# A change to a kernel

A Trainium2 kernel in raw Bass. Each change is traced through the code before it is run; then its result is given, and at the end why.

## The inputs

From the reference program:

~~~python
D_MODEL = 1024
BATCH = 1
SEQ = 256
DEPTH = 2
N_A_LAYERS = DEPTH // 2
N_B_LAYERS = DEPTH - N_A_LAYERS
CONV_WIDTH = 31
FOX_HEADS = 16
FOX_HEAD_DIM = D_MODEL // FOX_HEADS
MEM_LEN = 256
MEM_HEADS = 4
MEM_HEAD_DIM = D_MODEL // MEM_HEADS
D_FF = 4 * D_MODEL
Q_BLOCK = 128
RMS_EPS = 1e-6
LN_EPS = 1e-5
DEPTH_2 = 1
GLA_HEADS = 4
GLA_DK = D_MODEL // 16
GLA_DV = D_MODEL // 8
GLA_LOWRANK = 16
GLA_TAU = 16.0
GLA_CHUNK = 64
MOBA_HEADS = 4
MOBA_DH = 128
MOBA_BLOCK = 256
MOBA_TOPK = 3
MOBA_QCHUNK = 32
NUM_BUCKETS = 32
MAX_DISTANCE = 128
MAX_EXACT = NUM_BUCKETS // 2
D_FF_2 = 2816
FFN_RES = 0.5
EPS = 1e-6
N_MOD = 9
GLA_QK_W = GLA_HEADS * GLA_DK
GLA_V_W = GLA_HEADS * GLA_DV
MOBA_W = MOBA_HEADS * MOBA_DH
IN_SIZES = (GLA_QK_W, GLA_QK_W, GLA_V_W, GLA_LOWRANK, GLA_V_W, MOBA_W, MOBA_W, MOBA_W, D_MODEL, D_MODEL)
IN_WIDTH = sum(IN_SIZES)
_drawn_inputs = setup_inputs
def setup_inputs(seed=0):
    out = dict(first_inputs(seed))
    for name, value in second_inputs(seed + 1).items():
        if name != "x":
            out[name + "_2"] = value
    return out
def setup_inputs(seed=0):
    import zlib
    import numpy as np
    out = dict(_drawn_inputs(seed))
    spreads = {}
    factors = {'norm_mix_g': 2.958,
     'norm_mem_g': 8.0,
     'norm_memsrc_g': 8.0,
     'conv_pw1_b': 7.222,
     'conv_dw_b': 3.766,
     'conv_ln_g': 2.925,
     'conv_ln_b': 8.0,
     'kv_norm_g': 5.936,
     'b_ada_2': 6.522,
     'norm_ff1_2': 7.2,
     'norm_mix_2': 4.668,
     'b_gla_lr_2': 8.0,
     'gla_norm_2': 8.0,
     'rel_bias_2': 4.323,
     'norm_ff2_2': 7.532}
    for name, (base, spread) in spreads.items():
        noise = np.random.default_rng([zlib.crc32(name.encode()), seed]).standard_normal(out[name].shape)
        drawn = base * np.exp(spread * noise) if base else spread * noise
        out[name] = __import__('jax').numpy.asarray(drawn.astype(out[name].dtype))
    for name, factor in factors.items():
        out[name] = (out[name] * factor).astype(out[name].dtype)
    return out
~~~

## The kernel

This version passes the check below. Parts that the changes do not touch are left out, as marked.

~~~python
from contextlib import ExitStack
import numpy as np
import concourse.bass as bass
from concourse import mybir
F32 = mybir.dt.float32
F32R = mybir.dt.float32r
BF16 = mybir.dt.bfloat16
ACT = mybir.ActivationFunctionType
ALU = mybir.AluOpType
AX = mybir.AxisListType
P = 128
D = 1024
T = 256
KT = D // P
PAIRS = KT // 2
TT = T // P
FF = 4096
KF = FF // P
# ... lines 19 to 30 left out
NL = len(LEVELS)
SEGMENT = KT
# ... lines 33 to 38 stand in the diff
COLUMNS = [
    ("mix0", KT), ("mix1", KT), ("memq0", KT), ("memq1", KT), ("src0", KT), ("src1", KT),
# ... lines 41 to 87 left out
OPEN = ["foxo"]
TILEWISE = [name for name in RESIDUALS if name not in OPEN]
LAST = PAIRS - 1
# ... lines 91 to 115 left out
FOLDED = ["fox", "ffa", "mixn", "ffb", "final2"]
# ... lines 117 to 154 left out
def program(nc, dram, out):
    ctx = ExitStack()
    with ctx:
        cursor = [-(-nc.sbuf_base // 32) * 32]
        def place(name, shape, dt=F32, at=None):
            size = int(np.prod(shape[1:])) * (2 if dt == BF16 else 4)
            if at is None:
                at = cursor[0]
                cursor[0] += -(-size // 32) * 32
            return nc.alloc_sbuf_tensor_at(name, shape, dt, offset=at)
        raw = place("raw", [P, RING, KT * 256])
        wsplit = place("wsplit", [P, RING, 2, KT * 256], F32R)
# ... lines 167 to 173 stand in the diff
        rstd = place("rstd", [P, T])
        var = place("var", [P, T])
        cols = place("cols", [P, NCOL])
        mod = place("mod", [P, N_MOD * KT])
        cact = place("cact", [P, D])
        ones = place("ones", [P, P])
# ... lines 180 to 194 stand in the diff
        mk0 = phased("mk0", [P, KT, T], 24)
        mv0 = phased("mv0", [P, TT, D], 32)
# ... lines 197 to 203 left out
        spill = phased("spill", [P, 2, 2 * T], 59)
# ... lines 205 to 211 stand in the diff
        fk = phased("fk", [P, KT, T], 48)
        fv = phased("fv", [P, TT, D], 56)
        fo = phased("fo", [P, 2, KT, T], 40, F32R)
# ... lines 215 to 220 stand in the diff
        mq1 = phased("mq1", [P, KT, T], 40)
        inT = phased("inT", [P, 16, T], 0)
        inV = phased("inV", [P, TT, D], 16)
# ... lines 224 to 234 left out
        lmask = phased("lmask", [P, NL + 1, P], 58.5)
# ... lines 236 to 243 stand in the diff
        def pb(name, shape):
# ... lines 245 to 252 left out
        def S(name):
            if name not in sems:
                sems[name] = ctx.enter_context(nc.semaphore(name))
            return sems[name]
# ... lines 257 to 265 left out
        def groups(eng, n_chunks, body, unroll=RING, lead=0, tail=0, begun=0):
            first = lead
            last = max(first, (n_chunks - tail) // unroll * unroll)
            if last - first < 2 * unroll:
                first = last = begun
# ... lines 271 to 288 left out
        def _(sp):
# ... lines 290 to 305 left out
            sp.dma_start(mem_h[1][:], dram["memT"]).then_inc(S("mem_loaded"), 16)
# ... lines 307 to 333 left out
        def _(pe):
# ... lines 335 to 337 left out
            def acc_free(st, a, known_a):
# ... lines 339 to 341 left out
                    pe.wait_ge(S("memory_kept"), a + (st.base - KT - 1))
# ... lines 343 to 349 stand in the diff
                return nc.tensor.matmul(dst[:, 0:T], lo_w, h[:, 0, :], start=False, stop=stop,
# ... lines 351 to 370 left out
            def split_values():
                st = STAGE["memv1"]
                for c in range(st.chunks):
                    weights_ready(st, c)
                    pe.wait_ge(S("memory_kept"), 3 * (KT // 2) + c - 1)
                    for kt in range(KT):
                        if c == 0:
                            pe.wait_ge(S("mem_lo"), kt // 2 + 1)
# ... lines 379 to 385 stand in the diff
                        if c == 0 and kt == KT // 2 - 1:
# ... lines 387 to 433 left out
            def linear(name, h, ready, after=None, steps=False, parts=False, begun=()):
# ... lines 435 to 502 left out
                def part(c, p):
# ... lines 504 to 542 left out
            def norm_sums(name, pairs=range(PAIRS), filler=0):
                q = norm_index(name)
                first = LAST - 1 if name in FOLDED else 0
# ... lines 546 to 602 left out
            def attention(name, q, k, v, prob, probT, extra, dh, ready, leads=(), between={}, values_ready={}):
# ... lines 604 to 626 left out
                def queries(kt):
                    first = P * kt if causal else 0
                    return first, T * kt - first
                def turn(h):
# ... lines 631 to 634 left out
                    for kt in range(TT):
                        first, at = queries(kt)
# ... lines 637 to 640 left out
                def values(h):
# ... lines 642 to 650 left out
                    for dt in range(max(1, dh // P)):
                        for kt in range(TT):
                            first, at = queries(kt)
# ... lines 654 to 769 left out
            def fox_values(s):
# ... lines 771 to 774 left out
                for kt in range(TT):
                    first, at = P * kt, P * kt
# ... lines 777 to 912 left out
            attention("moba", inT[:, 8:12, :], inT[:, 12:16, :],
# ... lines 914 to 916 left out
                      between={0: lambda: gate_chunk(5, 5), 1: lambda: gate_chunk(6, 6),
                               2: lambda: gate_chunk(7, 7, span=([4, 5, 6, 7], True, False)),
# ... lines 919 to 926 stand in the diff
            linear("gu2", hA, pair_ready(norm_base("ffb")))
            residual("dn2", hid, {c: [(S("gu2_lo"), c + 1)] for c in range(KF2)}, "final2")
        @block.scalar
        def _(act):
            def wait(sem, value):
                act.wait_ge(S(sem), value)
            def split_hi(st, c, known):
# ... lines 934 to 938 left out
                nc.scalar.activation(wsplit[:, slot, 0, 0:elems_of(n)], raw[:, slot, 0:elems_of(n)],
                                     ACT.Copy).then_inc(S("w_hi"), 1)
            def low(st, a, known_a, width=T):
# ... lines 942 to 979 left out
            def memory_out(name, dest, after=None):
                st = STAGE[name]
                for c in range(st.chunks):
                    n = st.base + c
                    wait("native_done" if st.native else "chunk_done", n + 1)
                    nc.scalar.activation(dest(c), acc[:, n % 2, :, 0:T], ACT.Copy).then_inc(S("memory_kept"), 1)
# ... lines 986 to 991 left out
            def norm_root(name):
# ... lines 993 to 995 left out
                if name == "ffa":
                    inverse_root("norm_root", 2 * q, stat[:, 1, :], rstd[:], 1 / D, col("eps_sq"))
                else:
                    inverse_root("norm_root", 2 * q, stat[:, 0, :], root_of(name), 1 / D, col("rms_eps"))
            def norm_hi(name, dest, which=0, shift=None, pairs=range(PAIRS)):
                nb = norm_base(name) + PAIRS * which
                for p in pairs:
# ... lines 1003 to 1009 stand in the diff
                        if single and j == 0:
                            wait("first_h", SINGLE.index(name) + 1)
# ... lines 1012 to 1018 stand in the diff
                    last.then_inc(S("norm_hi"), 1)
# ... lines 1020 to 1022 left out
            def norm(name, src, ready, dests, shift=None):
# ... lines 1024 to 1026 left out
                for i, dest in enumerate(dests):
                    norm_hi(name, dest, i, shift)
            def residual(name, norm_name, dests, shift=None):
# ... lines 1030 to 1033 left out
                def last_tiles():
                    q = norm_index(norm_name)
                    for j in range(2 if deferred else 0):
                        kt = 2 * LAST + j
                        if j == 0:
# ... lines 1039 to 1045 stand in the diff
                        if j == 0:
                            wait("x_tile", TILEWISE.index(name) + 1)
                        else:
                            for sem, value in ready(LAST):
# ... lines 1050 to 1052 left out
                        elif j == 0:
                            wait("norm_stat", stat_count(q) + LAST - 1)
                        nc.scalar.activation(aux[:, square_at(norm_name, LAST), j, :], x[:, kt, :],
# ... lines 1056 to 1078 left out
                if norm_name == "ffa":
                    wait("norm_var", norm_index("ffa") + 1)
                    inverse_root("out1_root", 0, stat[:, 0, :], aux[:, 0, 1, :], 1 / D, col("rms_eps"))
                for i, dest in enumerate(dests):
                    norm_hi(norm_name, dest, i, shift)
            def hidden_hi(name, dest):
                def post(c, known):
# ... lines 1086 to 1095 stand in the diff
                hi = hidden_hi(up, hid)
                n = STAGE[up].chunks
                linear(up, post=lambda c, known: hi(c - 1, known - 1) if known >= 1 else None,
                       flush=lambda: hi(n - 1, n - 1))
            def gated_feed_forward(gu):
                hi = hidden_hi(gu, hid)
                n = STAGE[gu].chunks
                def post(c, known):
                    if known >= 1:
                        hi(c - 1, known - 1)
# ... lines 1106 to 1110 left out
            def attention(name, scale, prob, probT, dest, leads=(), between={}):
                _, n_heads, n_groups = next(a for a in ATTENTIONS if a[0] == name)
                b, gb = head_base(name)
                per_group = n_heads // n_groups
                tiles = 2 if name.startswith("mem") else 1
                def exps(h):
                    wait("att_max", 2 * (b + h + 1))
                    if h >= 2:
                        wait("att_turn", b + h - 1)
                    for qt in range(TT):
                        at = 2 * h + qt
                        last = nc.scalar.activation(prob[:, h % 2, qt, :], score[:, h % 2, qt, :], ACT.Exp,
                                                    bias=small[:, 1, at:at + 1], scale=scale,
                                                    accum_out=small[:, 2, at:at + 1])
                    last.then_inc(S("att_exp"), 1)
                def out_hi(g):
                    wait("att_out", b + per_group * (g + 1))
                    nc.scalar.activation(dest(g * tiles, tiles), stat[:, 0:tiles, :], ACT.Copy).then_inc(S("att_hi"), 1)
                leads = list(leads) + [None] * 3
                for i in range(3):
                    if leads[i]:
                        leads[i]()
                    if i < 2:
                        exps(i)
                for h in range(n_heads):
                    wait("att_turn", b + h + 1)
                    if h >= 2:
                        wait("att_out", b + h - 1)
                    src, dst = turned[:], probT[:, h % 2, :, :]
                    if name in ("fox", "moba"):
                        used = T + P
                        src = src.rearrange("p a t -> p (a t)")[:, 0:used]
                        dst = dst.rearrange("p a t -> p (a t)")[:, 0:used]
                    nc.scalar.activation(dst, src, ACT.Copy).then_inc(S("att_turned"), 1)
                    if h + 2 < n_heads:
                        exps(h + 2)
                    if h in between:
                        between[h]()
                    if (h + 1) % per_group == 0:
# ... lines 1150 to 1156 stand in the diff
                nc.scalar.activation(za_, z, ACT.Abs).then_inc(S(sem + "_ln"), 1)
                wait(sem + "_ln", 1)
# ... lines 1159 to 1165 left out
            def memory_gain(layer, kts):
                for kt in kts:
                    if layer == 0:
                        wait("mem_scaled", kt // 2 + 1)
                    else:
                        wait("mem_h", kt + 1)
                    nc.scalar.activation(mem_h[layer][:, kt, :], mem_h[1][:, kt, :], ACT.Copy,
                                         scale=col(f"src{layer}", kt)).then_inc(S("mem_h"), 1)
# ... lines 1174 to 1192 left out
            nc.scalar.activation(ident_bf[:], ident[:], ACT.Copy).then_inc(S("ident_bf"), 1)
            def copy_biases(c):
                row = rel_rows[:, c, :]
                wait("rel_made", c + 1)
                nc.scalar.activation(row, turned[:].rearrange("p a t -> p (a t)"),
                                     ACT.Copy, scale=float(P) ** 0.5).then_inc(S("rel_copied"), 1)
# ... lines 1199 to 1223 left out
            def ln_root():
                wait("log_table", LN_TABLE)
                wait("ln_stat", 2)
# ... lines 1227 to 1233 stand in the diff
                    wait("ln_lo", p - 1)
                for j in range(2):
# ... lines 1236 to 1238 left out
                    last = nc.scalar.activation(tsum[:, p % 2, j, :], conv[:, kt, :], ACT.Identity,
# ... lines 1240 to 1248 left out
            beside = {
# ... lines 1250 to 1253 left out
                (1, 0): lambda: (ln_silu(0), ln_silu(1), ln_hi(0)),
                (1, 1): lambda: (pw2_hi(0), ln_silu(2), ln_hi(1)),
                (1, 2): lambda: (pw2_hi(1), ln_silu(3)),
                (1, 3): lambda: (ln_hi(2), ln_hi(3), pw2_hi(2), pw2_hi(3)),
            }
            memory_out("memk0", lambda c: mk0[:, 2 * c:2 * c + 2, :], copy_biases)
# ... lines 1260 to 1266 stand in the diff
            for i in range(2):
                act.wait_ge(spilled[i], 16 * KT // 2)
            residual("pw2", "memq0", [hA])
            memory_attention(0, prob0, probT0, hM)
            residual("memo0", "ff0", [hA])
            feed_forward("up0")
            residual("down0", "fox", [hA])
            norm_hi("fox", hB, 1, pairs=[0, 1])
# ... lines 1275 to 1302 left out
            def fox_turned(h):
# ... lines 1304 to 1306 left out
                nc.scalar.activation(probT1[:, h % 2, :, :].rearrange("p a t -> p (a t)")[:, 0:T + P],
                                     turned[:].rearrange("p a t -> p (a t)")[:, 0:T + P],
                                     ACT.Copy).then_inc(S("att_turned"), 1)
# ... lines 1310 to 1312 left out
            for s in range(FOX_PAIRS):
# ... lines 1314 to 1323 left out
                nc.scalar.activation(fo[:, 0, s, :], stat[:, 0, :], ACT.Copy).then_inc(S("att_hi"), 1)
# ... lines 1325 to 1335 left out
            nc.scalar.activation(gain_sq[:], gain_sq[:], ACT.Identity, bias=col("rms_eps")).then_inc(S("gain_sq"), 1)
# ... lines 1337 to 1362 left out
            def behind_mixing(stage):
                def post(c, known):
# ... lines 1365 to 1370 left out
                    elif stage == "ingates" and c == VALUES_AT:
# ... lines 1372 to 1374 left out
                        nc.scalar.activation(o_gla[:], score[:].rearrange("p a b t -> p (a b) t"),
                                             ACT.Copy).then_inc(S("gla_kept"), 1)
                        wait("gla_scores", NL + 2)
                        act.dma_start(toep[:], skewed).then_inc(S("toep_loaded"), 16)
                    elif stage == "ingates" and c == ROOT_AT:
                        wait("gla_var", 2)
                        inverse_root("gla_root", 0, tsum[:], aux[:])
                return post
            skewed = bass.AP(tensor=skew_dram.tensor, offset=P - 1,
# ... lines 1384 to 1387 left out
            for c in range(ROOT_AT):
# ... lines 1389 to 1397 stand in the diff
            hi = hidden_hi("branch", hM)
            def branch(c, known):
                wait("acc_summed", STAGE["ingates"].acc_base + c + 1)
                nc.scalar.activation(gates[:, c, :, :], gates[:, c, :, :], ACT.Sigmoid).then_inc(S("gate_ready"), 1)
                if known >= 1:
                    hi(c - 1, known - 1)
            st = STAGE["branch"]
            linear("branch", post=branch, flush=lambda: hi(KT - 1, KT - 1), late=True)
# ... lines 1406 to 1410 left out
        def _(dve):
# ... lines 1412 to 1415 left out
            def split_lo(st, c, known):
# ... lines 1417 to 1420 left out
                V.tensor_tensor(wsplit[:, slot, 1, 0:e], raw[:, slot, 0:e], wsplit[:, slot, 0, 0:e].bitcast(F32),
                                ALU.subtract).then_inc(S("w_lo"), 1)
# ... lines 1423 to 1433 left out
            def linear(name, dest=None, before=None, early=None, post=None, flush=None, width=T, straight=False,
                       steps=False, combine=None, urgent=None, split=True):
                st = STAGE[name]
                def body(c, known):
# ... lines 1438 to 1445 left out
                    elif last:
                        if known == 0 and name in DEFERRED:
                            wait("norm_lo", norm_base(DEFERRED[name]) + PAIRS)
# ... lines 1449 to 1469 left out
            def operand_h(norm_name, p, src, gain):
                if p >= 2:
                    wait("norm_lo", norm_base(norm_name) + p - 1)
                for j in range(2):
                    kt = 2 * p + j
                    last = V.tensor_scalar(tsum[:, p % 2, j, :], src[:, kt, :], gain(kt), None, ALU.mult)
# ... lines 1476 to 1483 stand in the diff
                def add(a, ka, part, scalars, op):
                    par = (st.acc_base + ka) % 2
                    halves = open_acc(st, a) if name in OPEN else acc[:, par, :, part * T:(part + 1) * T]
                    if scalars is None:
                        pair = x[:, 2 * a:2 * a + 2, :]
                        return V.tensor_tensor(pair, pair, halves, ALU.add)
                    for j in range(2):
                        kt = 2 * a + j
                        last = V.scalar_tensor_tensor(out=x[:, kt, :], in0=halves[:, j, :], scalar=scalars(kt),
                                                      in1=x[:, kt, :], op0=op, op1=ALU.add)
                    return last
                def last_tile(a, ka, j, scalars):
# ... lines 1496 to 1509 left out
                    if operand:
# ... lines 1511 to 1515 left out
                        h, dest = tsum[:, a % 2, j, :], operand[1]
                        V.tensor_scalar(h, x[:, kt, :], operand[2](kt), None,
                                        ALU.mult).then_inc(S("norm_h" if j else "tile_h"), 1)
                        for low in range(2 * j):
                            if low == 0:
# ... lines 1521 to 1528 stand in the diff
                    if a != LAST or name not in TILEWISE:
                        wait("chunk_done", (a + 1) * st.per_acc + st.base)
                    if a == LAST and name in TILEWISE:
                        if operand:
                            wait("norm_lo", norm_base(operand[0]) + LAST - 1)
                        for j in range(1 if st.per_acc > 1 else 0, 2):
                            last_tile(a, ka, j, first)
                        return
                    if name in OPEN:
                        add(a, ka, 0, first, ALU.add if bias else ALU.mult).then_inc(S("acc_summed"), 1)
                    else:
                        add(a, ka, 0, first, ALU.add if bias else ALU.mult).then_inc(S("x_half"), 1)
# ... lines 1541 to 1546 left out
                def weigh(p):
                    wait("gain_sq", 2)
                    for q in range(0 if p == 1 else p, p + 1):
                        if q >= 1:
                            wait("weighted", q)
                        for j in range(2):
# ... lines 1553 to 1555 left out
                            else:
                                last = V.scalar_tensor_tensor(out=lowp[:, j, :], in0=squares, scalar=weight,
# ... lines 1558 to 1586 left out
            def norm_scale(name):
                q = norm_index(name)
                wait("norm_root", 2 * q + 1)
                if name == "ffa":
                    V.tensor_scalar(var[:], stat[:, 1, :], 1.0 / D, RMS_EPS * RMS_EPS, ALU.mult, ALU.add).then_inc(S("norm_var"), 1)
                else:
                    V.tensor_scalar(var[:], stat[:, 0, :], 1.0 / D, RMS_EPS, ALU.mult, ALU.add).then_inc(S("norm_var"), 1)
# ... lines 1594 to 1597 left out
            def norm_apply(name, src, dest, gain, which=0, shift=None, pairs=range(PAIRS)):
# ... lines 1599 to 1608 stand in the diff
                    if p == 0 and single:
                        wait("first_hi", SINGLE.index(name) + 1)
                        lo_tile(0).then_inc(S("first_lo"), 1)
                        wait("norm_hi", nb + 1)
                        lo_tile(1).then_inc(S("norm_lo"), 1)
# ... lines 1614 to 1621 stand in the diff
                    last.then_inc(S("norm_lo"), 1)
                for p in pairs:
                    if which or p >= 2:
                        wait("norm_lo", nb + p - 1)
                    for j in range(2):
                        kt = 2 * p + j
                        last = V.scalar_tensor_tensor(out=tsum[:, p % 2, j, :], in0=src[:, kt, :], scalar=gain(kt),
# ... lines 1629 to 1642 left out
            def norm_in_place(name, sem):
                norm_scale(name)
                for p in range(PAIRS):
                    for j in range(2):
                        kt = 2 * p + j
                        last = V.scalar_tensor_tensor(out=x[:, kt, :], in0=x[:, kt, :],
# ... lines 1649 to 1651 left out
            def lo_of(name, dest, pair):
                def lo(c, known):
# ... lines 1654 to 1664 stand in the diff
                st = STAGE[up]
                lo = lo_of(up, hid, True)
                def square(c, known):
                    par = (st.acc_base + known) % 2
                    t = tsum[:, par, :, :]
                    wait("acc_summed", c + (st.acc_base + 1))
                    V.scalar_tensor_tensor(out=t, in0=t, scalar=0.0, in1=t, op0=ALU.max, op1=ALU.mult).then_inc(S(f"{up}_r"), 1)
                linear(up, early=lambda c, known: lo(c - 1, known - 1) if known >= 1 else None, post=square,
                       flush=lambda: lo(st.chunks - 1, st.chunks - 1))
                add_to_x(down)
            def gated_feed_forward(gu, dn, gain, ahead=None, beside={}):
                st = STAGE[gu]
                lo = lo_of(gu, hid, False)
# ... lines 1678 to 1699 left out
            def attention(name, scale, prob, dest, leads=(), between={}):
                _, n_heads, n_groups = next(a for a in ATTENTIONS if a[0] == name)
                b, gb = head_base(name)
                per_group = n_heads // n_groups
                tiles = 2 if name.startswith("mem") else 1
                def largest(h):
                    wait("att_scores", b + h + 1)
                    V.tensor_reduce(small[:, 0, 2 * h:2 * h + 2], score[:, h % 2, :, :], AX.X, ALU.max).then_inc(S("att_max"), 1)
                    wait("att_max", 2 * (b + h) + 1)
                    V.tensor_scalar(small[:, 1, 2 * h:2 * h + 2], small[:, 0, 2 * h:2 * h + 2], -scale, None,
                                    ALU.mult).then_inc(S("att_max"), 1)
                def normalise(h):
                    wait("att_exp", b + h + 1)
                    V.reciprocal(small[:, 3, 2 * h:2 * h + 2], small[:, 2, 2 * h:2 * h + 2]).then_inc(S("att_inv"), 1)
                    wait("att_inv", b + h + 1)
                    V.tensor_tensor(prob[:, h % 2, :, :], prob[:, h % 2, :, :],
                                    small[:, 3, 2 * h:2 * h + 2].unsqueeze(2).to_broadcast([P, TT, T]),
                                    ALU.mult).then_inc(S("att_prob"), 1)
                def out_lo(g):
                    wait("att_hi", gb + g + 1)
                    V.tensor_tensor(dest(1, g * tiles, tiles), stat[:, 0:tiles, :],
                                    dest(0, g * tiles, tiles).bitcast(F32), ALU.subtract).then_inc(S("att_lo"), 1)
                leads = list(leads) + [None] * 3
                for i in range(2):
                    if leads[i]:
                        leads[i]()
                    largest(i)
                normalise(0)
                if leads[2]:
                    leads[2]()
                for h in range(n_heads):
                    if h + 1 < n_heads:
                        normalise(h + 1)
                    if h + 2 < n_heads:
                        largest(h + 2)
                    if h in between:
                        between[h]()
# ... lines 1737 to 1743 stand in the diff
                          leads=[lambda: (chunk(0, 0), chunk(1, 1)), lambda: chunk(2, 2), lambda: chunk(3, 3)])
# ... lines 1745 to 1799 left out
            for c in range(KT):
                expand(c)
                if c == 5:
                    norm_scale("mem")
                    for p in range(PAIRS):
                        m = mem_h[1][:, 2 * p:2 * p + 2, :]
                        V.tensor_tensor(m, m, spread(mu[:], 2), ALU.mult).then_inc(S("mem_scaled"), 1)
            conv_taps(KT * TAPS, KT)
            def ln_fold(into, first, second, done):
                V.tensor_tensor(tsum[:, into, :, :], first, second, ALU.add).then_inc(S("ln_folded"), 1)
# ... lines 1810 to 1812 left out
            ln_fold(1, conv[:, 4:6, :], conv[:, 6:8, :], 2)
# ... lines 1814 to 1821 stand in the diff
            wait("ln_mean", 1)
            for p in range(PAIRS):
                c2 = conv[:, 2 * p:2 * p + 2, :]
                V.tensor_tensor(c2, c2, spread(mu[:], 2), ALU.subtract).then_inc(S("ln_centred"), 1)
# ... lines 1826 to 1830 left out
            ln_fold(0, tsum[:, 0, :, :], tsum[:, 1, :, :], LN_SQUARES)
            split_lo(STAGE["memv1"], 2, 2)
            wait("ln_root", 1)
            V.tensor_scalar(var[:], stat[:, 0, :], 1.0 / D, LN_EPS, ALU.mult, ALU.add).then_inc(S("ln_var"), 1)
            wait("ln_var", 1)
            wait("ln_root", 2)
            wait("ln_centred", PAIRS)
# ... lines 1838 to 1845 stand in the diff
                                ALU.mult).then_inc(S("ln_r"), 1)
# ... lines 1847 to 1852 left out
            ln_lo(0)
# ... lines 1854 to 1888 left out
            V.scalar_tensor_tensor(out=small[:, 3, :], in0=small[:, 0, :], scalar=0.0, in1=small[:, 1, :],
                                   op0=ALU.min, op1=ALU.subtract).then_inc(S("logf_ready"), 1)
# ... lines 1891 to 1896 left out
            V.tensor_tensor(negc[0:HEADS, :], turned[0:HEADS, 0, :], negc_part[0:HEADS, 0, :],
                            ALU.subtract).then_inc(S("negc_rest"), 1)
# ... lines 1899 to 1901 left out
            V.tensor_tensor(negc_part[0:HEADS, 2, :], negc[0:HEADS, :], negc_part[0:HEADS, 1, :],
                            ALU.subtract).then_inc(S("negc_ready"), 1)
# ... lines 1904 to 1931 left out
            for s in range(FOX_PAIRS):
# ... lines 1933 to 1947 left out
                V.tensor_tensor(fo[:, 1, s, :], stat[:, 0, :], fo[:, 0, s, :].bitcast(F32),
                                ALU.subtract).then_inc(S("att_lo"), 1)
# ... lines 1950 to 1970 left out
            def final1_root():
                wait("out1_root", 1)
                V.tensor_scalar(aux[:, 1, 1, :], stat[:, 0, :], 1.0 / D, RMS_EPS, ALU.mult, ALU.add).then_inc(S("out1_var"), 1)
# ... lines 1974 to 1976 left out
            def final1_pair(p):
                for kt in (2 * p, 2 * p + 1):
                    last = V.scalar_tensor_tensor(out=x[:, kt, :], in0=x[:, kt, :], scalar=col("final1", kt),
# ... lines 1980 to 1997 left out
            def behind_incols(c, known):
# ... lines 1999 to 2001 left out
                elif c == 1:
                    wait("lr_z_ln", 3)
                    V.scalar_tensor_tensor(out=loga[:], in0=loga[:], scalar=0.0, in1=za[:],
                                           op0=ALU.min, op1=ALU.subtract).then_inc(S("loga_ready"), 1)
# ... lines 2006 to 2055 left out
            def gla_gate():
                wait("gla_kept", 1)
                V.tensor_tensor(of, of, auxf, ALU.mult).then_inc(S("gla_norm"), 1)
                wait("gla_norm", 1)
                V.scalar_tensor_tensor(out=of, in0=of, scalar=col("gla"), in1=inT[:, 4:8, :].rearrange("p a t -> p (a t)"),
# ... lines 2061 to 2070 stand in the diff
                               2: gla_gate, 3: lambda: (gla_lo(), gate_chunk(7, 7))})
            lo = lo_of("branch", hM, False)
            st = STAGE["branch"]
            for c in range(KT):
                par = (st.acc_base + c) % 2
                t = tsum[:, par, :, :]
# ... lines 2077 to 2110 left out
        def _(pool):
# ... lines 2112 to 2114 left out
            wait("norm_lo", norm_base("fox") + PAIRS)
# ... lines 2116 to 2130 left out
    before = (i[:, None] <= i[None, :]).astype(np.float32)
# ... lines 2132 to 2191 left out
    for layer in range(2):
# ... lines 2193 to 2237 left out
~~~

## The check

Each version is built for the chip and then run in the instruction-level simulator with its race detector on. The run must end, and the outputs must be finite and agree with the reference within bounds. A version can fail by a data race, a semaphore race, a deadlock, NaN or inf, wrong values, a read of memory that it has not written, or a refusal by the build. The simulator fills memory that was never written with NaN and refuses most reads of bytes that still belong to an earlier tile.

## Change 1, to the kernel above

~~~diff
--- before.py
+++ after.py
@@ -33,6 +33,8 @@
 N_MOD = 9
 HALF = D // 2
 SKEW = 512
+LOW_AT = T + 8
+PITCH = 2 * T + 8
 BUCKETS = 32
 MEMORY = ["memk0", "memv0", "memk1", "memv1"]
 NATIVE = ["pw1", "memk0", "memv0", "memk1"]
@@ -167,7 +169,10 @@
         x = place("x", [P, KT, T])
         rel_rows = place("rel_rows", [P, G_HEADS, SKEW], at=cursor[0])
         hA_at = cursor[0]
-        hA = place("hA", [P, KT, 2 * T], F32R)
+        operand = place("operand", [P, KT, PITCH], F32R)
+        wide = operand[:]
+        hA = bass.AP(tensor=wide.tensor, offset=wide.offset,
+                     ap=[list(wide.ap[0]), [PITCH, KT], [LOW_AT, 2], [1, T]])
         tsum = place("tsum", [P, 2, 2, T])
         aux = place("aux", [P, 2, 2, T])
         lowp = place("lowp", [P, 2, T])
@@ -180,15 +185,16 @@
         ident = place("ident", [P, P])
         ident_bf = place("ident_bf", [P, P], BF16)
         mask_bf = place("mask_bf", [P, 2 * P], BF16)
-        ones_bf = place("ones_bf", [P, P], BF16)
         small = place("small", [P, 4, TT * HEADS])
         ada_w = place("ada_w", [P, 2, HALF])
         region = cursor[0]
         KB = 1024
         def phased(name, shape, kb, dt=F32):
             return place(name, shape, dt, at=region + int(kb * KB))
-        hid = phased("hid", [P, KF, 2 * T], 0, F32R)
-        hM = phased("hM", [P, KT, 2 * T], 0, F32R)
+        def halves(t):
+            return t[:].rearrange("p k (s t) -> p k s t", s=2)
+        hid = halves(phased("hid", [P, KF, 2 * T], 0, F32R))
+        hM = halves(phased("hM", [P, KT, 2 * T], 0, F32R))
         pw1_h = place("pw1_h", [P, KT, T], at=hA_at)
         gain_sq = place("gain_sq", [P, KT, P], at=hA_at)
         mem_h = [phased("mem_h0", [P, KT, T], 0), phased("mem_h1", [P, KT, T], 16)]
@@ -205,7 +211,7 @@
         mq0 = phased("mq0", [P, KT, T], 40)
         prob0 = phased("prob0", [P, 2, TT, T], 49)
         probT0 = phased("probT0", [P, 2, TT, T], 53)
-        hB = phased("hB", [P, KT, 2 * T], 0, F32R)
+        hB = halves(phased("hB", [P, KT, 2 * T], 0, F32R))
         mk1 = phased("mk1", [P, KT, T], 24)
         mv1 = phased("mv1", [P, KT // 2, TT, T], 32)
         fq = phased("fq", [P, KT, T], 40)
@@ -215,6 +221,7 @@
         negc_row = phased("negc_row", [P, FOX_PAIRS, T], 24, BF16)
         tri = phased("tri", [P, TT, T], 32)
         negc = phased("negc", [P, T], 34)
+        ones_bf = phased("ones_bf", [P, P], 37, BF16)
         negc_part = phased("negc_part", [P, 3, T], 35, BF16)
         prob1 = phased("prob1", [P, 2, TT, T], 16)
         probT1 = phased("probT1", [P, 2, TT, T], 20)
@@ -236,8 +243,8 @@
         glrT = phased("glrT", [32, T], 62.5)
         o_gla = phased("o_gla", [P, G_HEADS, T], 48)
         toep = phased("toep", [P, G_HEADS, 3 * P], 42)
-        mo = phased("mo", [P, 2, D], 16, F32R)
-        gl = phased("gl", [P, 4, 2 * T], 40, F32R)
+        mo = halves(phased("mo", [P, 2, 2 * T], 16, F32R))
+        gl = halves(phased("gl", [P, 4, 2 * T], 40, F32R))
         prob2 = phased("prob2", [P, 2, TT, T], 54)
         probT2 = phased("probT2", [P, 2, TT, T], 58)
         assert region + 64 * KB <= nc.sbuf_usable_end, (region + 64 * KB, nc.sbuf_usable_end)
@@ -343,7 +350,7 @@
                 elif st.acc_base + known_a >= 2:
                     pe.wait_ge(S("acc_summed"), a + (st.acc_base - 1))
             def tile_of(hl):
-                return lambda kt: hl[:, kt, :].rearrange("p (s t) -> p s t", s=2)
+                return lambda kt: hl[:, kt, :, :]
             def block_cols(dst, w, lo_w, h, start, stop):
                 nc.tensor.matmul(dst.rearrange("p (s t) -> p s t", s=2), w, h, start=start, stop=False,
                                  skip_group_check=True)
@@ -379,7 +386,7 @@
                         w, lo_w = (wsplit[:, c, i, kt * T:(kt + 1) * T] for i in range(2))
                         for tt in range(TT):
                             dst = acc[:, c % 2, tt, 0:T]
-                            hi, lo = (hA[:, kt, i * T + tt * P:i * T + (tt + 1) * P] for i in range(2))
+                            hi, lo = (hA[:, kt, i, tt * P:(tt + 1) * P] for i in range(2))
                             nc.tensor.matmul(dst, hi, w, start=kt == 0, stop=False, skip_group_check=True)
                             nc.tensor.matmul(dst, hi, lo_w, start=False, stop=False, skip_group_check=True)
                             mm = nc.tensor.matmul(dst, lo, w, start=False, stop=kt == KT - 1, skip_group_check=True)
@@ -919,8 +926,7 @@
                                3: lambda: gate_chunk(7, 7, span=([0, 1, 2, 3], False, True))})
             gb = head_base("moba")[1]
             def branch_tile(kt):
-                hl = gl[:, kt, :] if kt < 4 else mo[:, kt - 4, 0:2 * T] if kt in (4, 5) else hA[:, kt, :]
-                return hl.rearrange("p (s t) -> p s t", s=2)
+                return gl[:, kt, :, :] if kt < 4 else mo[:, kt - 4, :, :] if kt in (4, 5) else hA[:, kt, :, :]
             linear("branch", branch_tile, {0: [(S("gla_lo"), 1)], 4: [(S("att_lo"), gb + 1)], 5: [(S("att_lo"), gb + 2)],
                                   6: [(S("att_lo"), gb + 3)], 7: [(S("att_lo"), gb + 4)]})
             residual("out", hM, {c: [(S("branch_lo"), c + 1)] for c in range(KT)}, "ffb")
@@ -1003,7 +1009,7 @@
                     single = p == 0 and which == 0 and name in SINGLE
                     if shift is None and not single:
                         wait("norm_h", nb + p + 1)
-                        nc.scalar.activation(dest[:, 2 * p:2 * p + 2, 0:T], tsum[:, p % 2, :, :],
+                        nc.scalar.activation(dest[:, 2 * p:2 * p + 2, 0, :], tsum[:, p % 2, :, :],
                                              ACT.Copy).then_inc(S("norm_hi"), 1)
                         continue
                     for j in range(2):
@@ -1012,7 +1018,7 @@
                         else:
                             wait("norm_h", nb + p + 1)
                         at = 0 if shift is None else shift + 2 * p + j
-                        last = nc.scalar.activation(dest[:, 2 * p + j, 0:T], tsum[:, p % 2, j, :], ACT.Identity,
+                        last = nc.scalar.activation(dest[:, 2 * p + j, 0, :], tsum[:, p % 2, j, :], ACT.Identity,
                                                     bias=0.0 if shift is None else mod[:, at:at + 1])
                         if single and j == 0:
                             last.then_inc(S("first_hi"), 1)
@@ -1039,7 +1045,7 @@
                             wait("tile_h", TILED_OPERANDS.index(norm_name) + 1)
                         else:
                             wait("norm_h", norm_base(norm_name) + PAIRS)
-                        nc.scalar.activation(dests[0][:, kt, 0:T], tsum[:, LAST % 2, j, :],
+                        nc.scalar.activation(dests[0][:, kt, 0, :], tsum[:, LAST % 2, j, :],
                                              ACT.Copy).then_inc(S("norm_hi" if j else "tile_hi"), 1)
                     for j in range(2):
                         kt = 2 * LAST + j
@@ -1086,10 +1092,10 @@
                     wait(f"{name}_r", c + 1)
                     par = (STAGE[name].acc_base + known) % 2
                     if dest is hid and name.startswith("up"):
-                        out_ap = hid[:].rearrange("p (c j) t -> p c j t", j=2)[:, c, :, 0:T]
+                        out_ap = hid.rearrange("p (c j) s t -> p c j s t", j=2)[:, c, :, 0, :]
                         nc.scalar.activation(out_ap, tsum[:, par, :, :], ACT.Copy).then_inc(S(f"{name}_hi"), 1)
                     else:
-                        nc.scalar.activation(dest[:, c, 0:T], tsum[:, par, 0, :],
+                        nc.scalar.activation(dest[:, c, 0, :], tsum[:, par, 0, :],
                                              ACT.Copy).then_inc(S(f"{name}_hi"), 1)
                 return post
             def feed_forward(up):
@@ -1150,7 +1156,7 @@
                         out_hi(h // per_group)
             def memory_attention(layer, prob, probT, dest):
                 chunk = linear(f"memq{layer}", steps=True)
-                attention(f"mem{layer}", 1 / 16, prob, probT, lambda at, n: dest[:, at:at + n, 0:T],
+                attention(f"mem{layer}", 1 / 16, prob, probT, lambda at, n: dest[:, at:at + n, 0, :],
                           leads=[lambda: (chunk(0, 0), chunk(1, 1)), lambda: chunk(2, 2), lambda: chunk(3, 3)])
             def log_sigmoid(z, za_, zl_, sem, first):
                 wait(sem, first)
@@ -1227,7 +1233,7 @@
                 inverse_root("ln_root", 0, stat[:, 0, :], rstd[:], 1 / D, col("ln_eps"))
             def ln_hi(p):
                 wait("ln_r", p + 1)
-                nc.scalar.activation(hM[:, 2 * p:2 * p + 2, 0:T], tsum[:, p % 2, :, :], ACT.Copy).then_inc(S("ln_hi"), 1)
+                nc.scalar.activation(hM[:, 2 * p:2 * p + 2, 0, :], tsum[:, p % 2, :, :], ACT.Copy).then_inc(S("ln_hi"), 1)
             def ln_silu(p):
                 wait("ln_y", p + 1)
                 if p >= 2:
@@ -1260,7 +1266,7 @@
             memory_out("memv0", lambda c: mv0[:, :, c * T:(c + 1) * T])
             wait("skew_stored", 16 * G_HEADS)
             for p in range(PAIRS):
-                nc.scalar.activation(hA[:, 2 * p:2 * p + 2, 0:T], mem_h[1][:, 2 * p:2 * p + 2, :],
+                nc.scalar.activation(hA[:, 2 * p:2 * p + 2, 0, :], mem_h[1][:, 2 * p:2 * p + 2, :],
                                      ACT.Copy).then_inc(S("mem_hi"), 1)
             memory_out("memk1", spill_at(0), spill_out(0))
             memory_out("memv1", spill_at(1), spill_out(1))
@@ -1389,9 +1395,9 @@
                 gate_chunk(c, c)
             def gla_hi():
                 wait("gla_o", 1)
-                nc.scalar.activation(gl[:, :, 0:T], o_gla[:], ACT.Copy).then_inc(S("gla_hi"), 1)
+                nc.scalar.activation(gl[:, :, 0, :], o_gla[:], ACT.Copy).then_inc(S("gla_hi"), 1)
             attention("moba", float(P) ** -0.5, prob2, probT2,
-                      lambda at, n: mo[:, at:at + 1, 0:T] if at < 2 else hA[:, 4 + at:5 + at, 0:T],
+                      lambda at, n: mo[:, at:at + 1, 0, :] if at < 2 else hA[:, 4 + at:5 + at, 0, :],
                       leads=[None, lambda: gate_chunk(3, 3), lambda: gate_chunk(4, 4)],
                       between={0: lambda: gate_chunk(5, 5), 1: lambda: gate_chunk(6, 6),
                                2: gla_hi, 3: lambda: gate_chunk(7, 7)})
@@ -1476,8 +1482,8 @@
                 last.then_inc(S("norm_h"), 1)
             def operand_lo(norm_name, p, dest):
                 wait("norm_hi", norm_base(norm_name) + p + 1)
-                V.tensor_tensor(dest[:, 2 * p:2 * p + 2, T:2 * T], tsum[:, p % 2, :, :],
-                                dest[:, 2 * p:2 * p + 2, 0:T].bitcast(F32), ALU.subtract).then_inc(S("norm_lo"), 1)
+                V.tensor_tensor(dest[:, 2 * p:2 * p + 2, 1, :], tsum[:, p % 2, :, :],
+                                dest[:, 2 * p:2 * p + 2, 0, :].bitcast(F32), ALU.subtract).then_inc(S("norm_lo"), 1)
             def add_to_x(name, gain=None, bias=None, operand=None):
                 st = STAGE[name]
                 n = LAST * TILEWISE.index(name) if name not in OPEN else 0
@@ -1521,8 +1527,8 @@
                                 wait("tile_hi", i + 1)
                             else:
                                 wait("norm_hi", norm_base(operand[0]) + PAIRS)
-                            V.tensor_tensor(dest[:, 2 * a + low, T:2 * T], tsum[:, a % 2, low, :],
-                                            dest[:, 2 * a + low, 0:T].bitcast(F32),
+                            V.tensor_tensor(dest[:, 2 * a + low, 1, :], tsum[:, a % 2, low, :],
+                                            dest[:, 2 * a + low, 0, :].bitcast(F32),
                                             ALU.subtract).then_inc(S("norm_lo" if low else "tile_lo"), 1)
                 def combine(a, ka):
                     first = bias or gain
@@ -1599,10 +1605,10 @@
                 nb = norm_base(name) + PAIRS * which
                 single = which == 0 and name in SINGLE
                 def lo_tile(kt):
-                    t, hi = tsum[:, kt // 2 % 2, kt % 2, :], dest[:, kt, 0:T].bitcast(F32)
+                    t, hi = tsum[:, kt // 2 % 2, kt % 2, :], dest[:, kt, 0, :].bitcast(F32)
                     if shift is None:
-                        return V.tensor_tensor(dest[:, kt, T:2 * T], t, hi, ALU.subtract)
-                    return V.scalar_tensor_tensor(out=dest[:, kt, T:2 * T], in0=t,
+                        return V.tensor_tensor(dest[:, kt, 1, :], t, hi, ALU.subtract)
+                    return V.scalar_tensor_tensor(out=dest[:, kt, 1, :], in0=t,
                                                   scalar=mod[:, shift + kt:shift + kt + 1], in1=hi,
                                                   op0=ALU.add, op1=ALU.subtract)
                 def lo(p):
@@ -1614,8 +1620,8 @@
                         return
                     wait("norm_hi", nb + p + 1)
                     if shift is None:
-                        last = V.tensor_tensor(dest[:, 2 * p:2 * p + 2, T:2 * T], tsum[:, p % 2, :, :],
-                                               dest[:, 2 * p:2 * p + 2, 0:T].bitcast(F32), ALU.subtract)
+                        last = V.tensor_tensor(dest[:, 2 * p:2 * p + 2, 1, :], tsum[:, p % 2, :, :],
+                                               dest[:, 2 * p:2 * p + 2, 0, :].bitcast(F32), ALU.subtract)
                     else:
                         for j in range(2):
                             last = lo_tile(2 * p + j)
@@ -1654,11 +1660,11 @@
                     wait(f"{name}_hi", c + 1)
                     par = (STAGE[name].acc_base + known) % 2
                     if pair:
-                        d = hid[:].rearrange("p (c j) t -> p c j t", j=2)[:, c, :, :]
-                        V.tensor_tensor(d[:, :, T:2 * T], tsum[:, par, :, :], d[:, :, 0:T].bitcast(F32),
+                        d = hid.rearrange("p (c j) s t -> p c j s t", j=2)[:, c, :, :, :]
+                        V.tensor_tensor(d[:, :, 1, :], tsum[:, par, :, :], d[:, :, 0, :].bitcast(F32),
                                         ALU.subtract).then_inc(S(f"{name}_lo"), 1)
                     else:
-                        V.tensor_tensor(dest[:, c, T:2 * T], tsum[:, par, 0, :], dest[:, c, 0:T].bitcast(F32),
+                        V.tensor_tensor(dest[:, c, 1, :], tsum[:, par, 0, :], dest[:, c, 0, :].bitcast(F32),
                                         ALU.subtract).then_inc(S(f"{name}_lo"), 1)
                 return lo
             def feed_forward(up, down):
@@ -1737,7 +1743,7 @@
                     if (h + 1) % per_group == 0:
                         out_lo(h // per_group)
             def in_hl(dest, first):
-                return lambda part, at, n: dest[:, first + at:first + at + n, part * T:(part + 1) * T]
+                return lambda part, at, n: dest[:, first + at:first + at + n, part, :]
             def memory_attention(layer, queries, prob, dest):
                 chunk = plain(f"memq{layer}", queries, steps=True)
                 attention(f"mem{layer}", 1 / 16, prob, in_hl(dest, 0),
@@ -1814,8 +1820,8 @@
             ln_fold(0, tsum[:, 0, :, :], tsum[:, 1, :, :], LN_MEAN)
             for p in range(PAIRS):
                 wait("mem_hi", p + 1)
-                V.tensor_tensor(hA[:, 2 * p:2 * p + 2, T:2 * T], mem_h[1][:, 2 * p:2 * p + 2, :],
-                                hA[:, 2 * p:2 * p + 2, 0:T].bitcast(F32), ALU.subtract).then_inc(S("mem_lo"), 1)
+                V.tensor_tensor(hA[:, 2 * p:2 * p + 2, 1, :], mem_h[1][:, 2 * p:2 * p + 2, :],
+                                hA[:, 2 * p:2 * p + 2, 0, :].bitcast(F32), ALU.subtract).then_inc(S("mem_lo"), 1)
             split_lo(STAGE["memv1"], 0, 0)
             wait("ln_stat", 1)
             V.tensor_scalar(mu[:], stat[:, 0, :], 1.0 / D, None, ALU.mult).then_inc(S("ln_mean"), 1)
@@ -1838,8 +1844,8 @@
             newton("ln_rstd", 0, var[:], rstd[:], mu[:])
             def ln_lo(p):
                 wait("ln_hi", p + 1)
-                V.tensor_tensor(hM[:, 2 * p:2 * p + 2, T:2 * T], tsum[:, p % 2, :, :],
-                                hM[:, 2 * p:2 * p + 2, 0:T].bitcast(F32), ALU.subtract).then_inc(S("ln_lo"), 1)
+                V.tensor_tensor(hM[:, 2 * p:2 * p + 2, 1, :], tsum[:, p % 2, :, :],
+                                hM[:, 2 * p:2 * p + 2, 0, :].bitcast(F32), ALU.subtract).then_inc(S("ln_lo"), 1)
             def ln_product(p):
                 wait("ln_sig", p + 1)
                 V.tensor_tensor(tsum[:, p % 2, :, :], tsum[:, p % 2, :, :], aux[:, p % 2, :, :],
@@ -2061,10 +2067,10 @@
                                        op0=ALU.mult, op1=ALU.mult).then_inc(S("gla_o"), 1)
             def gla_lo():
                 wait("gla_hi", 1)
-                V.tensor_tensor(gl[:, :, T:2 * T], o_gla[:], gl[:, :, 0:T].bitcast(F32), ALU.subtract).then_inc(S("gla_lo"), 1)
+                V.tensor_tensor(gl[:, :, 1, :], o_gla[:], gl[:, :, 0, :].bitcast(F32), ALU.subtract).then_inc(S("gla_lo"), 1)
             def moba_out(part, at, n):
-                hl = mo[:, at:at + 1, :] if at < 2 else hA[:, 4 + at:5 + at, :]
-                return hl[:, :, part * T:(part + 1) * T]
+                hl = mo[:, at:at + 1, :, :] if at < 2 else hA[:, 4 + at:5 + at, :, :]
+                return hl[:, :, part, :]
             attention("moba", float(P) ** -0.5, prob2, moba_out,
                       leads=[None, lambda: gate_chunk(3, 3), lambda: gate_chunk(4, 4)],
                       between={0: lambda: (gate_chunk(5, 5), gla_newton()), 1: lambda: gate_chunk(6, 6),
~~~

### Trace

1. Hunks in order.
   - Constants `LOW_AT = T + 8` = 264 and `PITCH = 2 * T + 8` = 520.
   - `hA` becomes a hand-built access pattern over a new tensor `operand`.
   - `ones_bf` leaves the linear area for region + 37 KiB. `hid`, `hM`, `hB`, `mo` and `gl` become four-dimensional views; `mo` shrinks from [P, 2, D] to [P, 2, 2T].
   - TensorE: `tile_of`, `split_values` and `branch_tile` index the half as its own dimension.
   - ScalarE: the high-half writes in `norm_hi`, `last_tiles`, `hidden_hi`, `memory_attention`, `ln_hi`, the memory split, `gla_hi` and the moba destination.
   - VectorE: the low-half writes in `operand_lo`, `last_tile`, `lo_tile`, `lo`, `lo_of`, `in_hl`, `mem_lo`, `ln_lo`, `gla_lo` and `moba_out`.
   - No semaphore, count or PSUM bank is altered.

2. Does the hand-built `hA` stay inside its tensor? `operand` has 8 * 520 = 4160 elements per partition. The last element named is 7 * 520 + 264 + 255 = 4159. The first is 0. The leading pair is copied from `wide.ap[0]`, the row step with 128 partitions, and `[PITCH, KT]`, `[LOW_AT, 2]`, `[1, T]` step only within a row. The Trainium skill's SBUF page says partitions come from dim 0 alone and warns that a later step of a whole row does not change partition; the largest later step is 520 against a row of 4160, so that trap is not entered.

3. Do high and low halves overlap? For kt = 0 the high half is 0..255 and the low half 264..519. For kt = 1 the high half starts at 520. For kt = 7 it is 3640..3895, with the low half at 3904..4159. Elements 256..263 of each row are written by nobody and named by nobody through `hA`, so no NaN can be read from the gap.

4. Space. `operand` takes 4160 * 4 = 16640 bytes, where the old `hA` took 8 * 512 * 4 = 16384, so growth is 256. Both are multiples of 32. `ones_bf` took 128 * 2 = 256 in the linear area and no longer does. `region` stays at its old byte, and `assert region + 64 * KB <= nc.sbuf_usable_end` has the same value. That closes the total exactly.

5. Aliases of `hA`: `pw1_h` is 8 * 256 * 4 = 8192 bytes at `hA_at`, `gain_sq` 4096, `rel_rows` 4 * 512 * 4 = 8192 from the same cursor. All fit in 16640. Could the new row pitch change who collides? All three lie in bytes 0..8191. The old rows of 2048 bytes put kt 0..3 there; the new rows of 2080 put kt 0..3 there up to 8319. Row 3's low half starts at element 3 * 520 + 264 = 1824, byte 7296, and row 4 starts at byte 8320. So the colliding rows remain 0..3, and no previously free row is drawn in. `wait("skew_stored", 16 * G_HEADS)` still precedes the first `hA` write in the memory split.

6. `gain_sq` against the moba use of `hA`: for `at` = 2, 3 the rows are 6 and 7, from byte 12480. Clear of `gain_sq`'s 4096.

7. Shapes, memory split, p = 0: destination `hA[:, 0:2, 0, :]` is [P, 2, 256], source `mem_h[1][:, 0:2, :]` is [P, 2, 256]. p = 3 takes rows 6..7. VectorE writes `hA[:, 0:2, 1, :]` after `wait("mem_hi", p + 1)`. TensorE reads `hA[:, kt, i, tt * P:(tt + 1) * P]`; tt = 1 is 128..255, the columns `i * T + tt * P` named before. It waits for `mem_lo` at kt // 2 + 1. Order and contents agree.

8. Moving operand: `hl[:, kt, :, :]` is [P, 2, 256] with inner step 1, 512 columns, the limit for one matmul and for one bank. The outer step is 264 for `hA` and 256 elsewhere, 1056 bytes being a multiple of the 4-byte element. `h[:, 0, :]` in the low-weight product selects the high half.

9. `hid`: `halves` splits `(s t)` with s = 2. For up0, c = 0, `hid.rearrange("p (c j) s t -> p c j s t", j=2)[:, 0, :, 0, :]` is [P, 2, 256] over rows 0, 1; c = 15 gives rows 30, 31. The test `dest is hid` compares a name now bound to one view; `feed_forward` passes that same object, so it still holds. In `lo_of`, `d[:, :, 1, :]` and `d[:, :, 0, :]` match `tsum[:, par, :, :]`. Inside `add` the local `halves` shadows the helper only in that function, and `operand` in `add_to_x` is a parameter; neither reaches back to the allocation.

10. `mo`: only 0:2T of each D-wide row was used by the old lines. Now row 1 starts 2048 bytes in, so it covers 16..20 KiB instead of 16..24. `attention` writes `mo[:, at:at + 1, 0, :]` from `stat[:, 0:1, :]`, both [P, 1, 256]; `moba_out` selects `part`. For the branch, kt 4 and 5 read `mo` rows 0 and 1, kt 6 and 7 read `hA` rows 6 and 7, which `4 + at` wrote. `gl` is 4 rows of 2048 bytes at 40..48, unchanged, ending where `o_gla` starts.

11. `ones_bf` at 37 KiB covers 37..37.25. Static neighbours in the forget-attention phase: `tri` 32..34, `negc` 34..35, `negc_part` 3 * 256 * 2 = 1536 bytes, 35..36.5, `fq` from 40. None overlaps. Which other tensors cover 37? Of the tensors printed, `mv0` 32..40, `hid` 0..64, and `mv1` 32..40. Any value put there before the first feed-forward would be destroyed by `hid` row 18.

12. When is `ones_bf` written? No printed line writes or reads it, and the diff moves no writer. The Pool queue shows `wait("norm_lo", norm_base("fox") + PAIRS)` followed by left-out lines. If the fill stands there, `down0` has been consumed, because the fox norm needs the finished `x`, so `hid` and `mv0` are dead. If it stands in the left-out setup lines, `hid` overwrites it and the result goes wrong. The deciding lines are left out.

13. Does `mv1` come back too early? `tri` and `negc` share its bytes, and `negc_row` at 24..28 shares `mk1`'s. The reload's waits are left out. A reload gated on the end of the forget attention would also cover `ones_bf`; one gated only on the cumulative sums would not. No printed line shows a fault.

14. Engine legality: all changed ScalarE and VectorE operands are at most partition plus two free dimensions, fp32 width, starting at partition 0. `bitcast(F32)` keeps the element size. The low-half subtraction writes other bytes than it reads, so no overlap hazard arises.

15. Weighing: the pitch change is consistent in every printed producer and consumer, and the space total is unchanged to the byte. The riskiest new access is `ones_bf` at 37 KiB; the nearest support is the Pool wait for the fox norm, ahead of lines not printed, so it closes only in part. The forecast is that the version passes; the alternative, ranked next, is wrong values or a race on `ones_bf`.

Verdict before the run: it passes the check (chance of passing: 77 in 100).

### Result

The version read memory that it had not written, or went out of bounds.

~~~text
RuntimeError: Attempt to read data for sbuf tensor inV_103 (id: 60) accessed memory that's potentially conflicting with
  - mo_119 (line 166, 
~~~

## Trying a fix

The message, cut after `mo_119 (line 166, `, refuses a read of `inV_103` on bytes that conflict with `mo_119`. Both start at region + 16 KiB. `inV` has rows of D = 1024 elements. The old `mo` had the same pitch, and its lines used only `0:2 * T`, so its rows lay on columns 0..511 of the two `inV` rows. The change to `[P, 2, 2 * T]` moves `mo` row 1 to elements 512..1023, `inV` row 0's right half. That half likely holds the moba values, as GLA_V_W and MOBA_W are 512 each. `out_hi(1)` and `out_lo(1)` write row 1 while heads 2 and 3 still need values. The repair can restore the D pitch under the four-dimensional view. Mending the allocation keeps every consumer's indexing. `hid`, `hM`, `hB` and `gl` kept their pitch.

~~~diff
--- before.py
+++ after.py
@@ -244,5 +244,5 @@
         o_gla = phased("o_gla", [P, G_HEADS, T], 48)
         toep = phased("toep", [P, G_HEADS, 3 * P], 42)
-        mo = halves(phased("mo", [P, 2, 2 * T], 16, F32R))
+        mo = phased("mo", [P, 2, D], 16, F32R)[:, :, 0:2 * T].rearrange("p k (s t) -> p k s t", s=2)
         gl = halves(phased("gl", [P, 4, 2 * T], 40, F32R))
         prob2 = phased("prob2", [P, 2, TT, T], 54)
~~~

Row 1 of `mo` returns to elements 1024..1535, so both rows write exactly the bytes of the passing version, and the right halves of `inV` stay intact. Slicing before the rearrange keeps s at step 256 and k at step 1024. Space is the old 16..24 KiB. The remaining risk is a fault hidden behind this one, above all `ones_bf` at 37 KiB if a later phase reads it; its readers are left out. Passing is judged likely. Chance of passing: 86 in 100.

The patched version passed the check.

The run confirms that restoring the D pitch in `mo` removes the refused read, and that `ones_bf` at 37 KiB passes this check; the patched version was not run on a chip. The patch cures the fault and gives up only the packing of `mo`. The moba columns remain a guess at left-out lines.

## Why change 1 failed

The rule that decides the case comes from the check: in most reads, bytes that another tensor has taken may not be read through the earlier one. It concerns the bytes accessed, since the repaired allocation still shares all 8192 bytes with `inV` and passes. Before the change, unused padding in each row protected the values. A chip would likely be harmed too, since both names are the same physical SBUF bytes and, if those are the moba values, the matmul would take attention outputs as values (not run).

The trace in hindsight. Step 10 stopped short. It says of `mo` "so it covers 16..20 KiB instead of 16..24", which holds for the allocation, and does not ask which bytes the rows use. The old view never used 16..24 whole; it used 16..18 and 20..22. Row 1 thus entered 18..20, which no `mo` access had touched. `inV = phased("inV", [P, TT, D], 16)` is printed with exactly the old `mo` shape and base, and no step names it. Moba needs values for all its heads while `mo` is filled head by head, which should have made that overlap suspect.

Step 5 asked this very question of `hA`'s aliases, whether a new pitch draws in free bytes, but it was not repeated for `mo`. Step 15 wrongly ranked `ones_bf` at 37 KiB as the riskiest access and forecast a pass; its weighing of the pitch change left out the tensors that share bytes with `mo`. The patched version keeps that placement, so the doubt in steps 11 to 13 was no fault under the check.

To carry over. When a tensor placed by hand over another is repacked with a smaller row pitch, intersect each row's new bytes with every alias still live. A smaller total can still move a row onto bytes that the old padding left alone.
